# A change to a kernel

A Trainium2 kernel in Tile. Each change is traced through the code before it is run; then its result is given, and at the end why.

## The inputs

From the reference program:

~~~python
D_MODEL = 2048
BATCH = 1
SEQ = 128
DEPTH = 1
DEC_BATCH = 1
DEC_SEQ = 256
PAST_LEN = 128
GRID_W = 64
N_HEADS_A = 16
HEAD_DIM_A = 64
WIDTH_A = N_HEADS_A * HEAD_DIM_A
NA_ROWS = 8
NA_COLS = 16
N_GROUPS_B = 8
GROUP_DIM_B = 128
WIDTH_B = N_GROUPS_B * GROUP_DIM_B
CHUNK = 128
MIX_WIDTH = WIDTH_A + WIDTH_B
IN_WIDTH = 3 * WIDTH_A + 2 * WIDTH_B
D_FF = 5632
N_MOD = 9
EPS = 1e-6
Q_BLOCK = 128
NEG_INF = -1e30
kernel_name = "hybrid_natten_gmlp_macaron_prefix_dit"
_first_inputs = setup_inputs
_narrow_inputs = setup_inputs
~~~

The reference program's inputs, by name, type and shape:

~~~text
x_prompt: float32 [1, 128, 2048]
x_sample: float32 [1, 256, 2048]
cache_k: float32 [1, 1, 128, 16, 64]
cache_v: float32 [1, 1, 128, 16, 64]
c: float32 [1, 2048]
c_ctx: float32 [2048]
w_ada: float32 [1, 2048, 18432]
b_ada: float32 [1, 18432]
ffn1_norm: float32 [1, 2048]
ffn1_w_gate: float32 [1, 2048, 5632]
ffn1_w_up: float32 [1, 2048, 5632]
ffn1_w_down: float32 [1, 5632, 2048]
mix_norm: float32 [1, 2048]
w_in: float32 [1, 2048, 5120]
rpb: float32 [1, 16, 15, 31]
gmlp_norm: float32 [1, 1024]
w_s: float32 [1, 8, 128, 128]
b_s: float32 [1, 8, 128]
out_norm_a: float32 [1, 1024]
out_norm_b: float32 [1, 1024]
w_out: float32 [1, 2048, 2048]
ffn2_norm: float32 [1, 2048]
ffn2_w_gate: float32 [1, 2048, 5632]
ffn2_w_up: float32 [1, 2048, 5632]
ffn2_w_down: float32 [1, 5632, 2048]
final_norm: float32 [2048]
~~~

## The kernel

This version passes the check below. Parts that the changes do not touch are left out, as marked.

~~~python
from collections import deque
from contextlib import ExitStack
import concourse.bass as bass
import concourse.tile as tile
from concourse import mybir
from concourse.masks import make_identity
F32 = mybir.dt.float32
F32R = mybir.dt.float32r
BF16 = mybir.dt.bfloat16
AF = mybir.ActivationFunctionType
ALU = mybir.AluOpType
AX = mybir.AxisListType
P = 128
D = 2048
KT = D // P
T = 384
TC = 128
FF = 5632
NFF = FF // P
NMOD = 9
HD = 64
CW = 512
CK = 4
NRAW = 3
NWP = 4
NADA = 2
EPS = 1e-6
GRID_W = 64
WIN = 16
NEG = -1e30
QUARTERS = (6, 6, 6, 4)
G0 = QUARTERS[0]
SEGS = ((0, TC), (TC, T))
TS = T + 2
BLOCKS = ((0, 2), (2, 4), (4, 6), (6, 8), (8, 12), (12, 16))
NPE = 0
ADA_UNITS = tuple(((0, k0, k1), (1, k0, k1)) for k0, k1 in BLOCKS) + ((tuple((2, k, k + 4) for k in range(0, NPE, 4)),) if NPE else ())
ADA_AFTER = (1,) * (28 + NPE)
NSEL = 4
KSL = (0, 0, 0, 6)
SPILL = (10, 14, 20, 26)
LATE = 6
SP0 = 46
ACTD = 2
NREST = 15
SP = (4, 228, 15, 4)
C_BADA = 0
C_G1 = C_BADA + NMOD * KT
C_GM = C_G1 + KT
C_G2 = C_GM + KT
C_GF = C_G2 + KT
C_NA = C_GF + KT
C_NB = C_NA + 8
C_NG = C_NB + 8
C_MASK = C_NG + 8
C_SEL = C_MASK + GRID_W
NPAR = C_SEL + NSEL
MIX_ORDER = (("qk", 0), ("v", 0), ("qk", 1), ("v", 1), ("qk", 2), ("qk", 3),
             ("vg", 0), ("u", 0), ("vg", 1), ("u", 1))
def stage_halves(st):
    k0, k1 = BLOCKS[st]
    pairs = [(g, k) for g in range(G0) for k in range(k0, k1)]
    return [pairs[i:i + 2] for i in range(0, len(pairs), 2)]
def plan():
    kinds, pieces = [], []
    wh = 0
    def take_a():
        pieces.append((len(kinds), None))
        kinds.append("A")
    def take_w():
        nonlocal wh
        if wh % 2 == 0:
            kinds.append("W")
            take_w.chunk = len(kinds) - 1
        pieces.append((take_w.chunk, wh % 2))
        wh += 1
# ... lines 77 to 93 left out
class Kernel:
    def __init__(self, ctx, tc, a):
        self.ctx, self.tc, self.nc, self.a = ctx, tc, tc.nc, a
    def setup(self):
        tc, nc, ctx, a = self.tc, self.nc, self.ctx, self.a
        self.main = ctx.enter_context(tc.tile_pool(name="main", bufs=1))
        self.rot = ctx.enter_context(tc.tile_pool(name="rot", bufs=2))
        self.wp = ctx.enter_context(tc.tile_pool(name="wp", bufs=NWP))
        self.acc = ctx.enter_context(tc.tile_pool(name="acc", bufs=5, space=bass.MemoryType.PSUM))
        self.mp = ctx.enter_context(tc.tile_pool(name="mp", bufs=3, space=bass.MemoryType.PSUM))
        self.dram = ctx.enter_context(tc.tile_pool(name="spill", bufs=1, space=bass.MemoryType.DRAM))
        self.par = self.tile1([P, NPAR], "par")
        self.ones = self.tile1([P, P], "ones")
        nc.vector.memset(self.ones, 1.0 / 1024.0)
# ... lines 108 to 115 left out
        self.x = [xall[:, k, :] for k in range(KT)]
        self.hh = self.tile1([P, KT, TS], "hh", F32R)
        self.hl = self.tile1([P, KT, TS], "hl", F32R)
        self.m = [self.tile1([P, KT, 2], f"m{j}") for j in range(NMOD)]
        self.s = self.tile1([P, KT, 2], "s")
        self.kinds, self.pieces = plan()
        self.order = {k: [i for i, x in enumerate(self.kinds) if x == k] for k in "WA"}
        self.issued = {"W": 0, "A": 0}
        self.freed = {"W": 0, "A": 0}
        self.next_split = 0
        self.pos = 0
        self.slot = 0
        self.at = {}
        self.late = True
        self.wide = False
        self.defer = deque()
        self.room = 2
        self.raw = {}
        self.split = {}
        self.bg = deque()
        self.lag = None
    def later(self, slot, fn):
        self.at.setdefault(max(slot, self.slot), []).append(fn)
    def tile1(self, shape, name, dt=F32):
        return self.main.tile(shape, dt, tag=name, name=name)
    def tmp(self, tag, shape=(P, T), pool=None, bufs=None):
        pool = pool or self.rot
        return pool.tile(list(shape), F32, tag=tag, name=tag, bufs=bufs)
    def bank(self, u=0):
        if u == 3 and self.wide:
            return self.misc()
        return self.acc.tile([P, CW], F32, tag="acc", name="acc")
    def misc(self):
        return self.mp.tile([P, CW], F32, tag="mp", name="mp")
    def pump(self):
        nc = self.nc
        room = {"W": self.room, "A": NADA}
        while True:
            can = [self.order[k][n] for k, n in self.issued.items()
                   if n < min(len(self.order[k]), self.freed[k] + room[k])]
            if not can:
                return
            c = min(can)
            k = self.kinds[c]
            if k == "A":
                raw = self.start.tile([P, CK * CW], F32, tag="rawa", name="rawa", bufs=NADA)
                src = self.a["wada_s"][self.issued[k]]
            else:
                raw = self.wp.tile([P, CK * CW], F32, tag="raw", name="raw", bufs=NRAW)
                src = self.a["ws"][self.issued[k]]
            (nc.gpsimd if k == "A" and self.issued[k] >= 6 else nc.sync).dma_start(out=raw, in_=src)
            self.raw[c] = raw
            self.issued[k] += 1
    def first_loads(self):
        nc = self.nc
        na = 2 * BLOCKS[0][1]
        xin = lambda k, n: nc.sync.dma_start(out=self.xall[:, k:k + n, :], in_=self.a["xT"][:, k:k + n, :])
        cols = CK * CW
        order = self.order["A"][:na - 1] + [self.order["W"][0], self.order["A"][na - 1]]
        for c in order:
            k = self.kinds[c]
            i = self.issued[k]
            if k == "A" and i < NADA:
                raw = self.start.tile([P, cols], F32, tag="rawa", name="rawa", bufs=NADA)
            else:
                raw = self.wp.tile([P, cols], F32, tag="raw", name="raw", bufs=NRAW)
            self.raw[c] = raw
            self.issued[k] += 1
            src = self.a["wada_s" if k == "A" else "ws"][i]
            if k == "W":
                w_raw, w_src = raw, src
                nc.sync.dma_start(out=raw[:, 0:1024], in_=src[:, 0:1024])
            elif i < na - 1:
                nc.sync.dma_start(out=raw, in_=src)
                if i == 1:
                    nc.sync.dma_start(out=self.par, in_=self.a["par"])
                    xin(0, 2)
            else:
                for c0 in range(0, cols, 512):
                    nc.sync.dma_start(out=raw[:, c0:c0 + 512], in_=src[:, c0:c0 + 512])
                nc.sync.dma_start(out=w_raw[:, 1024:cols], in_=w_src[:, 1024:cols])
                self.lent = set(self.order["A"][NADA:na])
        self.freed["A"] = na - NADA
        self.freed["W"] = NADA - na
    def ahead(self, n=NWP):
        nc = self.nc
        while len(self.split) < n and self.next_split < len(self.pieces):
            c, half = self.pieces[self.next_split]
            if half is not None:
                if c not in self.raw:
                    break
                src = self.raw[c][:, half * 1024:(half + 1) * 1024]
                hi = self.wp.tile([P, 1024], F32R, tag="whi", name="whi")
                lo = self.wp.tile([P, 1024], F32R, tag="wlo", name="wlo")
                nc.scalar.copy(hi, src)
                nc.vector.tensor_sub(lo, src, hi.bitcast(F32))
                self.split[self.next_split] = (hi, lo)
                if half == 1:
                    self.done(c)
            self.next_split += 1
    def done(self, c):
        del self.raw[c]
        self.freed["W" if c in self.lent else self.kinds[c]] += 1
        self.pump()
    def half(self):
        if not self.late or self.pos not in self.split:
            self.ahead()
        self.lagged()
        c, half = self.pieces[self.pos]
        assert half is not None
        parts = self.split.pop(self.pos)
        self.pos += 1
        for fn in self.at.pop(self.slot, ()):
            fn()
        self.slot += 1
        if self.bg:
            self.bg.popleft()()
        return parts
    def three(self, bank, wh, wl, xh, xl, first, last, n):
        nc = self.nc
        o, xh, xl = bank[:, :n], xh[:, :n], xl[:, :n]
        nc.tensor.matmul(o, lhsT=wl, rhs=xh, start=first, stop=False)
        nc.tensor.matmul(o, lhsT=wh, rhs=xl, start=False, stop=False)
        nc.tensor.matmul(o, lhsT=wh, rhs=xh, start=False, stop=last)
    def prod_w(self, banks, xs, kts, first, last, after=None, n=T):
        hi, lo = self.half()
        for u in range(4):
            for kk, kt in enumerate(kts):
                w0 = kk * CW + u * P
                self.three(banks[u], hi[:, w0:w0 + P], lo[:, w0:w0 + P], *xs(kt),
                           first and kk == 0, last and kk == 1, n)
            if last and after is not None:
                after(u)
    def prod_x(self, banks, xs, kts, first, last, after=None):
        nc = self.nc
        hi, lo = self.half()
# ... lines 252 to 262 left out
    def h_of(self, kt):
        return self.hh[:, kt, :], self.hl[:, kt, :]
    def ada_rows(self):
        nc = self.nc
        ct = self.tmp("ct", (P, KT, 2), bufs=1)
        nc.sync.dma_start(out=ct, in_=self.a["cT"])
        self.csil = self.start.tile([P, KT, 30 + NSEL], F32, tag="csil", name="csil", bufs=1)
        nc.vector.memset(self.csil, 0.0)
        nc.scalar.activation(self.csil[:, :, NSEL - 2:NSEL], ct, AF.Silu)
    def ada_chunk(self):
# ... lines 273 to 280 left out
        cols = nk * P
# ... lines 282 to 284 left out
        raw = self.raw[c]
# ... lines 286 to 296 left out
        sb = self.start.tile([P, CW], F32, tag="adasb", name="adasb", bufs=1)
# ... lines 298 to 301 left out
    def ada_unit(self, sb, unit, nk):
# ... lines 303 to 310 left out
        for part, (j, k0, k1) in enumerate(unit):
# ... lines 312 to 314 left out
        if j == 1:
# ... lines 316 to 319 left out
            else:
                self.shift_cols(k0, k1)
                self.make_raw(*range(k0, k1))
    def settle(self):
        while self.defer:
            self.defer.popleft()()
    def scales(self, j, cg, k0=0, k1=KT):
        nc = self.nc
        g = self.par[:, cg + k0:cg + k1]
        nc.vector.scalar_tensor_tensor(
            out=self.s[:, k0:k1, :], in0=self.m[j + 1][:, k0:k1, :], scalar=1.0,
            in1=g.rearrange("p (a b) -> p a b", b=1).to_broadcast([P, k1 - k0, 2]),
            op0=ALU.add, op1=ALU.mult)
        self.shift = self.m[j]
    def csb_load(self, kh, slot):
        nc = self.nc
        def load():
            self.csb = self.ada.tile([P, 2, 1024], F32, tag="csb", name="csb", bufs=1)
            src = self.a["crow"]
            nc.gpsimd.dma_start(out=self.csb, in_=bass.AP(tensor=src.tensor, offset=src.offset + kh * 1024,
                                                        ap=[[0, P], [D, 2], [1, 1024]]))
        def act():
            nc.scalar.activation(self.csb, self.csb, AF.Silu)
        self.later(slot, load)
        self.later(slot + ACTD, act)
    def ada_queue(self, seq, more=False):
        self.aq = list(seq)
        self.aq_dma = self.aq_done = 0
        self.aw = {}
        if not more:
            self.seen = {}
    def ada_pump(self):
        while self.aq_dma < min(self.aq_done + 3, len(self.aq)):
            j, kt, kh = self.aq[self.aq_dma]
            t = self.ada.tile([P, 1024], F32, tag="adaw", name="adaw", bufs=3)
            self.nc.gpsimd.dma_start(out=t, in_=self.a["wada_t"][j - 2, kt, kh])
            self.aw[self.aq_dma] = t
            self.aq_dma += 1
    def ada_tile(self):
        nc = self.nc
        if self.aq_done >= len(self.aq):
            return
        self.ada_pump()
        j, kt, kh = self.aq[self.aq_done]
        t = self.aw.pop(self.aq_done)
        for v in range(2):
            acc = self.m[j][:, kt, v:v + 1]
            init = acc if (j, kt) in self.seen else self.par[:, C_BADA + j * KT + kt:C_BADA + j * KT + kt + 1]
            scr = self.ada.tile([P, 1024], BF16, tag="scr", name="scr", bufs=1)
            nc.vector.tensor_tensor_reduce(out=scr, in0=t, in1=self.csb[:, v, :], scale=1.0, scalar=init,
# ... lines 370 to 372 left out
    def half_gate(self, j):
        self.nc.vector.tensor_scalar_mul(self.m[j], self.m[j], 0.5)
    def square(self, src):
        sq = self.tmp("sq", (P, TS))[:, :T]
        self.nc.scalar.square(sq, src)
        return sq
    def square_in(self, ssq, src, first):
        if first:
            self.nc.scalar.square(ssq, src)
        else:
            sq = self.square(src)
            self.nc.vector.tensor_add(ssq, ssq, sq)
    def grown(self, kt, ssq, raw, settle=True):
        if raw:
            self.raw_hi(kt)
# ... lines 388 to 390 left out
        def rest():
            if raw:
                self.raw_lo(kt)
            if kt:
                self.nc.vector.tensor_add(ssq, ssq, sq)
# ... lines 396 to 398 left out
    def rstd(self, sums, width):
        b = self.misc()
        self.nc.tensor.matmul(b[:, :T], lhsT=self.ones, rhs=sums, start=True, stop=True)
        return self.root(b, width)
    def root(self, b, width):
        nc = self.nc
        f = 1024.0 / width
        y, v, t, rs = self.tmp("sq", (P, TS))[:, :T], self.tmp("sq", (P, TS))[:, :T], self.tmp("t"), self.tmp("rs")
        nc.scalar.activation(y, b[:, :T], AF.Abs_reciprocal_sqrt, bias=self.eps, scale=f)
        nc.scalar.activation(v, b[:, :T], AF.Identity, bias=self.half_eps, scale=-0.5 * f)
        nc.vector.tensor_mul(t, y, y)
        nc.vector.tensor_mul(t, t, v)
        nc.vector.scalar_tensor_tensor(out=rs, in0=t, scalar=1.5, in1=y, op0=ALU.add, op1=ALU.mult)
        return rs
    def shift_cols(self, k0=0, k1=KT):
        nc = self.nc
        nc.scalar.copy(self.hh[:, k0:k1, T:TS], self.shift[:, k0:k1, :])
        nc.vector.tensor_sub(self.hl[:, k0:k1, T:TS], self.shift[:, k0:k1, :],
                             self.hh.bitcast(F32)[:, k0:k1, T:TS])
    def raw_hi(self, kt):
        nc = self.nc
        for v, (a, b) in enumerate(SEGS):
            nc.scalar.activation(self.hh[:, kt, a:b], self.x[kt][:, a:b], AF.Copy, scale=self.s[:, kt, v:v + 1])
    def raw_lo(self, kt):
        nc = self.nc
        for v, (a, b) in enumerate(SEGS):
            nc.vector.scalar_tensor_tensor(out=self.hl[:, kt, a:b], in0=self.x[kt][:, a:b],
                                           scalar=self.s[:, kt, v:v + 1], in1=self.hh.bitcast(F32)[:, kt, a:b],
                                           op0=ALU.mult, op1=ALU.subtract)
    def make_raw(self, *kts):
        for kt in kts:
            self.raw_hi(kt)
        for kt in kts:
            self.raw_lo(kt)
    def make_h(self, rs, *kts):
        for k in range(0, len(kts), 2):
            self.make_h_parts(self.make_h_norm(rs, *kts[k:k + 2]))
    def make_h_norm(self, rs, *kts):
        nc = self.nc
        pair = [(kt, self.tmp("t")) for kt in kts]
        for kt, t in pair:
            for v, (a, b) in enumerate(SEGS):
                nc.vector.scalar_tensor_tensor(out=t[:, a:b], in0=self.x[kt][:, a:b],
                                               scalar=self.s[:, kt, v:v + 1], in1=rs[:, a:b],
                                               op0=ALU.mult, op1=ALU.mult)
        return pair
    def make_h_parts(self, pair):
        nc = self.nc
        hf = self.hh.bitcast(F32)
        for kt, t in pair:
            for v, (a, b) in enumerate(SEGS):
                nc.scalar.activation(self.hh[:, kt, a:b], t[:, a:b], AF.Identity,
                                     bias=self.shift[:, kt, v:v + 1])
        for kt, t in pair:
            for v, (a, b) in enumerate(SEGS):
                nc.vector.scalar_tensor_tensor(out=self.hl[:, kt, a:b], in0=t[:, a:b],
                                               scalar=self.shift[:, kt, v:v + 1], in1=hf[:, kt, a:b],
                                               op0=ALU.add, op1=ALU.subtract)
    def make_h_later(self, rs, *kts):
        pair = self.make_h_norm(rs, *kts)
        self.later(self.slot + 1, lambda: self.make_h_parts(pair))
    def raw_out(self, src, rs):
        nc = self.nc
        t = self.tmp("t")
        nc.vector.tensor_mul(t, src[:, :T], rs)
        c = self.tmp("c", (P, 2))
        nc.vector.tensor_copy(c, src[:, T:TS])
        return t, c
    def glu(self, gi, u, src, rs=None, c=None):
# ... lines 468 to 472 left out
        if u % 2 == 0:
            self.lagged()
            self.sil = self.ffn.tile([P, T], F32, tag="sil", name="sil", bufs=2)
# ... lines 476 to 491 left out
    def lagged(self):
        if self.lag is not None:
            self.lag()
            self.lag = None
    def first_group(self, ssq, after):
        banks = [self.bank(u) for u in range(4)]
        rs = None
        for hf in range(8):
            self.prod_w(banks, self.h_of, (2 * hf, 2 * hf + 1), hf == 0, hf == 7,
                        lambda u: after(u, banks[u], rs), n=TS)
            if hf == 2:
                rs = self.rstd(ssq, float(D))
            if hf >= 4:
                self.make_h(rs, 2 * hf - 8, 2 * hf - 7)
        for i in range(4):
            self.later(self.slot + i, lambda kt=8 + 2 * i: self.make_h(rs, kt, kt + 1))
    def group_gu(self, gi):
        banks = [self.bank(u) for u in range(4)]
        for hf in range(8):
            self.prod_w(banks, self.h_of, (2 * hf, 2 * hf + 1), hf == 0, hf == 7,
                        lambda u: self.glu(gi, u, banks[u][:, :T]))
    def add_x(self, kt, src, gate):
        nc = self.nc
        for v, (a, b) in enumerate(SEGS):
            nc.vector.scalar_tensor_tensor(out=self.x[kt][:, a:b], in0=src[:, a:b], scalar=gate[:, kt, v:v + 1],
                                           in1=self.x[kt][:, a:b], op0=ALU.mult, op1=ALU.add)
    def put_y(self, kt, src, first):
        if first:
            self.nc.scalar.copy(self.x[kt], src[:, :T])
        else:
            self.nc.vector.tensor_add(self.x[kt], self.x[kt], src[:, :T])
    def join(self, ng, src, gate):
        free = range(2 * ng, 2 * G0)
        tiles = {}
        def load(kt):
            f = free[kt // 2 % len(free)]
            t = self.ffn.tile([P, TS], F32, tag=("gh", "gl")[kt % 2] + str(f), name="xo")
            self.nc.sync.dma_start(out=t[:, :T], in_=src[:, kt, :])
            tiles[kt] = t
        def add(kt):
            t = tiles.pop(kt)
            for v, (a, b) in enumerate(SEGS):
                self.nc.scalar.mul(self.x[kt][:, a:b], self.x[kt][:, a:b], gate[:, kt, v:v + 1])
            self.nc.vector.tensor_add(self.x[kt], self.x[kt], t[:, :T])
            if kt + 2 * len(free) < KT:
                load(kt + 2 * len(free))
        for kt in range(2 * len(free)):
            self.later(self.slot, lambda kt=kt: load(kt))
        for kt in range(KT):
            self.later(self.slot + 8 + 3 * kt // 2, lambda kt=kt: add(kt))
    def down(self, ng, gate, ssq, raw=False, first=False, final=False):
        nc = self.nc
        nch = ng // 2
# ... lines 545 to 549 left out
            def after(u):
                kt = 4 * dg + u
                if ssq is None:
                    self.put_y(kt, banks[u], first)
                else:
                    self.add_x(kt, banks[u], gate)
                    if final and kt >= KT - 2:
                        self.last_sum(kt, ssq)
                    else:
                        self.grown(kt, ssq, raw)
# ... lines 560 to 575 left out
        self.rs = self.root(bank, float(D))
    def open_ffn(self, st):
        self.ffn = st.enter_context(self.tc.tile_pool(name="ffn", bufs=1))
    def g_tile(self, f):
        self.gh[f] = self.ffn.tile([P, TS], F32R, tag=f"gh{f}", name=f"gh{f}")
        self.gl[f] = self.ffn.tile([P, TS], F32R, tag=f"gl{f}", name=f"gl{f}")
    def g_tiles(self):
        self.gh, self.gl = {}, {}
        for f in range(2 * G0):
            self.g_tile(f)
    def first_quarter_staged(self):
# ... lines 587 to 589 left out
        def after(st, g, u, bank):
            f = 2 * g + u // 2
            src = bank[:, :TS]
            if st == 0:
                tag = ("gh", "gl")[u % 2] + str(f)
                parts[f, u % 2] = self.ffn.tile([P, TS], F32, tag=tag, name="part_" + tag)
                if u % 2:
                    nc.vector.tensor_copy(parts[f, u % 2], src)
                else:
                    nc.scalar.copy(parts[f, u % 2], src)
                return
            part = parts[f, u % 2]
            if st < last:
                nc.vector.tensor_add(part, part, src)
                if st == last - 1:
                    nc.gpsimd.tensor_tensor(out=part[:, :T], in0=part[:, :T], in1=self.rs, op=ALU.mult)
                    def shifted():
                        for v, (a, b) in enumerate(SEGS):
                            nc.scalar.activation(part[:, a:b], part[:, a:b], AF.Identity,
                                                 bias=part[:, T + v:T + v + 1])
                    self.later(self.slot + 1, shifted)
                return
            tot = self.tmp("sq", (P, TS))[:, :T]
            nc.vector.tensor_add(tot, part[:, :T], src[:, :T])
            if u % 2 == 1:
                self.g_tile(f)
            self.glu(g, u, tot)
        slot = 0
        banks = {}
        for st, (k0, k1) in enumerate(BLOCKS):
            for pairs in stage_halves(st):
                hi, lo = self.half()
                order = [(kk, u) for kk in range(2) for u in range(4)]
                if k1 - k0 > 1:
                    order.sort(key=lambda o: o[1])
                if slot == 0:
                    for kk, u in order:
                        if kk == 0:
                            banks[pairs[0][0], u] = self.bank(u)
                    for w, x, i in ((hi, self.hh, 0), (hi, self.hl, 1), (lo, self.hh, 2)):
                        for kk, u in order:
                            w0 = kk * CW + u * P
                            nc.tensor.matmul(banks[pairs[0][0], u][:, :TS], lhsT=w[:, w0:w0 + P],
                                             rhs=x[:, kk, :], start=i == 0 and kk == 0, stop=i == 2 and kk == 1)
                    for u in range(4):
                        after(st, pairs[0][0], u, banks.pop((pairs[0][0], u)))
                    order = []
                for kk, u in order:
                    g, kt = pairs[kk]
                    if kt == k0:
                        banks[g, u] = self.bank(u)
                    w0 = kk * CW + u * P
                    self.three(banks[g, u], hi[:, w0:w0 + P], lo[:, w0:w0 + P], *self.h_of(kt),
                               kt == k0, kt == k1 - 1, TS if st < last else T)
                    if kt == k1 - 1:
                        after(st, g, u, banks.pop((g, u)))
                if slot < LATE:
                    self.ahead()
                self.settle()
                for _ in range(ADA_AFTER[slot] if slot < len(ADA_AFTER) else 0):
                    self.ada_chunk()
                slot += 1
    def open_mix(self, st):
        self.mix = st.enter_context(self.tc.tile_pool(name="mix", bufs=1))
    def mt(self, tag, shape, bufs=1):
        return self.mix.tile(list(shape), F32, tag=tag, name=tag, bufs=bufs)
    def group_qk(self, i, ssq=None):
        nc = self.nc
        qt = self.mt("qT", (P, 2, T), 2)
        kt_ = self.mt("kT", (P, 2, CW), 2)
        self.qT[i], self.kT[i] = qt, kt_
        self.later(self.slot + KSL[i], lambda: nc.sync.dma_start(
            out=kt_[:, :, T:CW], in_=self.a["ckT"][:, 2 * i:2 * i + 2, :]))
        def after(u, bank, rs=None):
            if rs is None:
                if u < 2:
                    nc.scalar.mul(qt[:, u, :], bank[:, :T], HD ** -0.5)
                else:
                    nc.vector.tensor_copy(kt_[:, u - 2, 0:T], bank[:, :T])
                return
            t, c = self.raw_out(bank, rs)
            if u < 2:
                nc.vector.tensor_scalar_mul(c, c, HD ** -0.5)
            for v, (a, b) in enumerate(SEGS):
                nc.scalar.activation(qt[:, u, a:b] if u < 2 else kt_[:, u - 2, a:b], t[:, a:b], AF.Identity,
                                     bias=c[:, v:v + 1], scale=HD ** -0.5 if u < 2 else 1.0)
# ... lines 676 to 692 left out
        def after(tt):
            for e in range(2):
                nc.scalar.copy(vs[e][:, tt, :], banks[tt][:, 256 * e:256 * (e + 1)])
# ... lines 696 to 700 left out
    def att_bias(self, pair, e):
        nc = self.nc
        mask = self.par[:, C_MASK:C_MASK + GRID_W].rearrange("p (a b) -> p a b", a=1).to_broadcast([P, 8, GRID_W])
        b = self.mt("bias", (P, 2, 256), 3)
        nc.sync.dma_start(out=b, in_=self.a["bias"][2 * pair + e])
        bv = b.rearrange("p a (r k) -> p (a r) k", k=GRID_W)
        nc.gpsimd.tensor_tensor(out=bv, in0=bv, in1=mask, op=ALU.add)
        self.bias[(pair, e)] = b
# ... lines 709 to 774 left out
    def att_ct(self):
        nc = self.nc
        pt = self.mt("pTc", (P, 2, TC), 2)
        b = self.misc()
        for e in range(2):
            nc.tensor.transpose(b[:, e * TC:(e + 1) * TC], self.SC[:, e, :], self.ident)
        nc.vector.tensor_copy(pt, b[:, 0:2 * TC].rearrange("p (a b) -> p a b", a=2))
        self.PTC = pt
# ... lines 783 to 799 left out
    def queue_att(self, i):
        for pr in range(2):
            self.bg += [lambda pr=pr: self.att_c(i, pr), lambda pr=pr: self.att_s(i, pr, 0),
                        lambda pr=pr: self.att_s(i, pr, 1), self.att_ct, lambda: self.att_t(0),
                        lambda: self.att_t(1), lambda pr=pr: self.att_v(i, pr)]
# ... lines 805 to 808 left out
        st = self.mt("st", (P, 2, 12), 2)
        def after(tt):
            nc.scalar.activation(vg[:, tt, :], banks[tt], AF.Gelu_apprx_tanh)
            for g in range(4):
                sq = self.tmp("sq", (P, TS))
                seg = vg[:, tt, g * P:(g + 1) * P]
                nc.vector.tensor_tensor_reduce(out=sq[:, 0:P], in0=seg, in1=seg, scale=1.0, scalar=0.0,
                                               op0=ALU.mult, op1=ALU.add,
                                               accum_out=st[:, 0, 4 * tt + g:4 * tt + g + 1])
        for hf in range(8):
            self.prod_x(banks, self.h_of, (2 * hf, 2 * hf + 1), hf == 0, hf == 7, after)
        def norm():
            v, y, t = (self.mt(n, (P, 12), 2) for n in ("n0", "n1", "n2"))
            nc.scalar.activation(y, st[:, 0, :], AF.Abs_reciprocal_sqrt, bias=self.eps, scale=1.0 / P)
            nc.vector.tensor_scalar(out=v, in0=st[:, 0, :], scalar1=1.0 / P, scalar2=EPS, op0=ALU.mult, op1=ALU.add)
            nc.vector.tensor_mul(t, y, y)
            nc.vector.scalar_tensor_tensor(out=t, in0=v, scalar=-0.5, in1=t, op0=ALU.mult, op1=ALU.mult)
            nc.vector.scalar_tensor_tensor(out=st[:, 1, :], in0=t, scalar=1.5, in1=y, op0=ALU.add, op1=ALU.mult)
            for tt in range(3):
                for g in range(4):
                    seg = vg[:, tt, g * P:(g + 1) * P]
                    nc.vector.tensor_scalar_mul(seg, seg, st[:, 1, 4 * tt + g:4 * tt + g + 1])
        def gate(g):
            gg = 4 * j + g
            b = self.misc()
            for tt in range(3):
                nc.tensor.matmul(b[:, tt * P:(tt + 1) * P], lhsT=vg[:, tt, g * P:(g + 1) * P],
                                 rhs=self.wsT[:, gg, :], start=True, stop=True)
            bs = self.bs[:, gg, :].rearrange("p (a b) -> p a b", a=1).to_broadcast([P, 3, P])
            nc.vector.scalar_tensor_tensor(out=self.x[8 + gg].rearrange("p (a b) -> p a b", a=3),
                                           in0=b[:, :T].rearrange("p (a b) -> p a b", a=3),
                                           scalar=self.par[:, C_NG + gg:C_NG + gg + 1], in1=bs,
                                           op0=ALU.mult, op1=ALU.add)
# ... lines 842 to 849 left out
        def after(u):
            gg = 4 * j + u
            t = self.tmp("t")
            nc.scalar.activation(t, banks[u][:, :T], AF.Gelu_apprx_tanh)
            nc.vector.tensor_mul(self.x[8 + gg], self.x[8 + gg], t)
            self.settle()
            self.defer.append(lambda: self.square_in(self.ssb, self.x[8 + gg], gg == 0))
            if u == 3:
                self.settle()
# ... lines 859 to 861 left out
    def out_h(self, rs, *kts):
        nc = self.nc
        ts = [(kt, self.tmp("t"), self.par[:, C_NA + kt:C_NA + kt + 1]) for kt in kts]
        for kt, t, g in ts:
            nc.vector.tensor_mul(t, self.x[kt], rs)
        for kt, t, g in ts:
            nc.scalar.activation(self.hh[:, kt, :T], t, AF.Copy, scale=g)
        for kt, t, g in ts:
            nc.vector.scalar_tensor_tensor(out=self.hl[:, kt, :T], in0=t, scalar=g,
                                           in1=self.hh.bitcast(F32)[:, kt, :T],
                                           op0=ALU.mult, op1=ALU.subtract)
    def mixer(self, ssq):
        nc, a = self.nc, self.a
        self.qT, self.kT, self.V, self.S, self.PT, self.bias = {}, {}, {}, {}, {}, {}
# ... lines 876 to 878 left out
        src = a["bs"]
        nc.sync.dma_start(out=self.bs, in_=bass.AP(tensor=src.tensor, offset=src.offset, ap=[[0, P], [P, 8], [1, P]]))
        keep = self.dram.tile([P, KT, T], F32, tag="keep", name="keep")
        self.keep = keep
        for k, sl in zip(range(0, KT, 4), SPILL):
# ... lines 884 to 898 left out
                def late(hf):
                    if j == 0:
                        return
                    if hf == 2:
                        assert not self.bg
                        self.rsa = self.rstd(self.ssa, 1024.0)
                    if hf in (3, 4, 5, 6):
                        self.out_h(self.rsa, 2 * hf - 6, 2 * hf - 5)
                    if hf in (5, 7):
                        self.x_back(2 * hf - 10)
# ... lines 909 to 913 left out
    def x_back(self, k):
        self.nc.sync.dma_start(out=self.xall[:, k:k + 4, :], in_=self.keep[:, k:k + 4, :])
    def mixer_tail(self, hf):
        if hf == 0:
            self.rsb = self.rstd(self.ssb, 1024.0)
        elif hf < 3:
            for kt in (4 + 4 * hf, 6 + 4 * hf):
                self.out_h(self.rsb, kt, kt + 1)
            if hf == 2:
                self.x_back(8)
                self.x_back(12)
    def w_out(self, gate, ssq):
        for dg in range(4):
# ... lines 927 to 930 left out
            def after(u):
                kt = 4 * dg + u
                self.add_x(kt, banks[u], gate)
                self.grown(kt, ssq, False)
# ... lines 935 to 941 left out
            self.nc.sync.dma_start(out=self.keep[:, 4 * dg:4 * dg + 4, :], in_=self.xall[:, 4 * dg:4 * dg + 4, :])
    def spread(self, runs, first, end):
        gap = ACTD + 2
        gaps = [0 if kh is None else gap for _, kh in runs]
        slots = [sl for sl in range(first, end) if sl not in self.ends]
        width = (len(slots) - sum(gaps)) / sum(n for n, _ in runs)
        pos = 0.0
        for (n, kh), g in zip(runs, gaps):
            if kh is not None:
                self.csb_load(kh, slots[int(pos) + 1])
            pos += g
            for i in range(n):
                self.later(slots[int(pos + i * width)], self.ada_tile)
            pos += n * width
    def run(self):
# ... lines 957 to 966 left out
        for n in groups:
            first += n
            self.ends.add(first - 1)
        self.ada_n = 0
        self.units = deque(ADA_UNITS)
        with ExitStack() as st:
            self.open_ffn(st)
            st0 = ExitStack()
            self.start = st0.enter_context(self.tc.tile_pool(name="start", bufs=1))
            self.ada_rows()
            self.first_loads()
            xin = lambda k, n=4: nc.sync.dma_start(out=self.xall[:, k:k + n, :], in_=a["xT"][:, k:k + n, :])
            self.gh, self.gl = {}, {}
            for _ in range(2 * BLOCKS[0][1] - 1):
                self.ada_chunk()
            self.ahead(1)
            self.ada_chunk()
            self.settle()
            self.ahead(2)
            self.pump()
            xin(2, 2)
            self.later(8, lambda: setattr(self, "room", NRAW))
            ssq = self.tmp("ssq")
            def squares(k):
                for kt in range(k, k + 4):
                    self.square_in(ssq, self.x[kt], kt == 0)
            def norm():
                self.rs = self.rstd(ssq, float(D))
            for k, sl in ((4, 6), (8, 12), (12, 18)):
                self.later(sl, lambda k=k: xin(k))
            for k, sl in ((0, 9), (4, 12), (8, 16), (12, 22)):
                self.later(sl, lambda k=k: squares(k))
            self.later(24, norm)
            one = [(2, k) for k in range(NPE, KT)] + [(j, k) for j in (3, 4) for k in range(KT)]
            two = [(j, k) for j in (5, 6, 7) for k in range(KT)]
            nrest = NREST
            self.ada_queue([(j, k, 0) for j, k in one] + [(j, k, 1) for j, k in one + two]
                           + [(j, k, 0) for j, k in two[:-nrest]])
            def switch():
                assert not self.units
                st0.close()
                self.ada = st.enter_context(self.tc.tile_pool(name="ada", bufs=1))
                self.wide = True
            self.later(31 + NPE, switch)
            n1, n2, n3, n4 = SP
            self.spread(((n1, 0),), SP0, 58)
            self.spread(((len(one) - n1, None), (len(one + two), 1), (len(two) - nrest - n3 - n4, 0)), 58, n2)
            if n3:
                self.spread(((n3, None),), n2, 249)
            if n4:
                self.spread(((n4, None),), 249, 264)
            self.later(LATE, lambda: setattr(self, "late", False))
            self.first_quarter_staged()
            for kt in range(0, BLOCKS[-1][0], 2):
                self.later(self.slot + kt, lambda kt=kt: self.make_h_later(self.rs, kt, kt + 1))
            self.down(QUARTERS[0], self.m[2], None, first=True)
            for qi, n in enumerate(QUARTERS[1:]):
                lastq = qi == len(QUARTERS) - 2
                if lastq:
                    self.half_gate(2)
                    self.join(n, a["xT"], self.m[2])
                for g in range(n):
                    self.group_gu(g)
                if lastq:
                    self.scales(3, C_GM)
                    ssq = self.tmp("ssq")
                self.down(n, self.m[2], ssq if lastq else None, raw=lastq)
# ... lines 1034 to 1040 left out
        with ExitStack() as st:
            self.ada = st.enter_context(self.tc.tile_pool(name="ada", bufs=1))
# ... lines 1043 to 1064 left out
            for k, n in ((0, 1), (1, 1)) + tuple((k, 2) for k in range(2, KT - 2, 2)) + ((KT - 2, 1), (KT - 1, 1)):
# ... lines 1066 to 1069 left out
                nc.sync.dma_start(out=a["out_y"][:, k:k + n, :], in_=self.xall[:, k:k + n, :])
def chunks(w, cols):
    import numpy as np
    parts = np.concatenate([w[:, c] for c in cols], axis=1)
    r, n = parts.shape
    k = CK * CW // n
    return parts.reshape(r // (k * P), k, P, n).transpose(0, 2, 1, 3).reshape(r // (k * P), P, CK * CW)
def layout(i):
    import numpy as np
    f = {k: np.asarray(v) for k, v in i.items()}
    f32 = np.float32
    def cols(v, n):
        return v.reshape(n, P).T
    qi = np.arange(P) % GRID_W
    ki = np.arange(GRID_W)
# ... lines 1085 to 1087 left out
    sel = (np.arange(P)[:, None] % 32 == np.arange(NSEL)[None, :]).astype(f32)
    par = np.concatenate([
        cols(f["b_ada"][0], NMOD * KT), cols(f["ffn1_norm"][0], KT), cols(f["mix_norm"][0], KT),
        cols(f["ffn2_norm"][0], KT), cols(f["final_norm"], KT), cols(f["out_norm_a"][0], 8),
        cols(f["out_norm_b"][0], 8), cols(f["gmlp_norm"][0], 8), mask, sel], axis=1)
    x = np.concatenate([f["x_prompt"][0], f["x_sample"][0]], axis=0)
    xT = x.T.reshape(KT, P, T).transpose(1, 0, 2)
    crow = np.stack([f["c_ctx"], f["c"][0]])
    cT = crow.T.reshape(KT, P, 2).transpose(1, 0, 2)
    wa = f["w_ada"][0]
    wada_s = []
    for j, k0, k1 in (part for unit in ADA_UNITS for part in unit):
        wada_s.append(chunks(wa, [slice(j * D + k0 * P, j * D + k1 * P)]))
    wada_s = np.concatenate(wada_s)
    wada_t = wa[:, 2 * D:].T.reshape(NMOD - 2, KT, P, 2, 1024).transpose(0, 1, 3, 2, 4)
    def gu(n, gi):
        cs = []
        for ff in (2 * gi, 2 * gi + 1):
            for w in ("w_gate", "w_up"):
                cs.append(f[f"{n}_{w}"][0][:, ff * P:(ff + 1) * P])
        return chunks(np.concatenate(cs, axis=1), [slice(0, CW)])
    def ffn(n, staged):
        res = []
        g0 = 0
        wd = f[f"{n}_w_down"][0]
        for qi_, ng in enumerate(QUARTERS):
            gs = [gu(n, g0 + g) for g in range(ng)]
            blocks = []
            if qi_ == 0 and staged:
                for st in range(len(BLOCKS)):
                    bs = [gs[g][k // CK, :, k % CK * CW:(k % CK + 1) * CW]
                          for pairs in stage_halves(st) for g, k in pairs]
                    blocks += bs
            if qi_ == 0 and staged:
                res.append(np.stack([np.concatenate(blocks[i:i + 4], axis=1) for i in range(0, len(blocks), 4)]))
            else:
                res += gs
# ... lines 1125 to 1128 left out
    ws = ffn("ffn1", True)
    wi = f["w_in"][0]
    for kind, j in MIX_ORDER:
        if kind == "qk":
            ws.append(chunks(wi, [slice(256 * j, 256 * (j + 1)), slice(1024 + 256 * j, 1024 + 256 * (j + 1))]))
        else:
            c0 = {"v": 2048, "u": 3072, "vg": 4096}[kind] + CW * j
            ws.append(chunks(wi, [slice(c0, c0 + CW)]))
    for dg in range(4):
        ws.append(chunks(f["w_out"][0], [slice(dg * CW, (dg + 1) * CW)]))
    ws += ffn("ffn2", False)
    ws = np.concatenate(ws)
    rpb = f["rpb"][0]
    dc = np.clip(ki[None, :] - qi[:, None] + WIN - 1, 0, 2 * WIN - 2)
    prow = np.arange(P) // GRID_W
    bias = np.empty((16, P, 2, 4, GRID_W), f32)
    for qt in range(2):
        for kr in range(4):
            dr = kr - (2 * qt + prow) + 7
            bias[:, :, qt, kr, :] = rpb[:, dr[:, None], dc]
    bias = bias.reshape(16, P, 2, 256)
    ck = f["cache_k"][0, 0].reshape(P, 8, P).transpose(2, 1, 0)
    cv = f["cache_v"][0, 0].reshape(P, 1024)
    wsT = f["w_s"][0].transpose(2, 0, 1)
    arrs = dict(par=par, xT=xT, cT=cT, crow=crow, wada_s=wada_s, wada_t=wada_t, ws=ws, bias=bias,
                ckT=ck, cv=cv, wsT=wsT, bs=f["b_s"][0])
    return {k: np.ascontiguousarray(v) for k, v in arrs.items()}
_OUTS = {"out_y": (P, KT, T), "out_k": (P, 8, TC), "out_v": (TC, 1024)}
def kernel(**inputs):
    import numpy as _np
    import concourse.bacc as _bacc
    from concourse.bass_utils import run_bass_kernel_spmd as _run
    arrays = layout(inputs)
    nc = _bacc.Bacc("TRN2", target_bir_lowering=False, num_devices=1)
    args = {}
    for name, v in arrays.items():
        args[name] = nc.dram_tensor(name, v.shape, mybir.dt.from_np(v.dtype), kind="ExternalInput").ap()
    for name, shape in _OUTS.items():
        args[name] = nc.dram_tensor(name, shape, F32, kind="ExternalOutput").ap()
    with tile.TileContext(nc) as tc:
        with ExitStack() as ctx:
            k = Kernel(ctx, tc, args)
            with tc.manual_schedule():
                k.run()
    r = _run(nc, [arrays], core_ids=[0]).results[0]
    y = r["out_y"].transpose(2, 1, 0).reshape(T, D)
    kk = r["out_k"].transpose(2, 1, 0).reshape(1, 1, TC, 16, HD)
    vv = r["out_v"].reshape(1, 1, TC, 16, HD)
    return (_np.ascontiguousarray(y[None, :TC]), _np.ascontiguousarray(y[None, TC:]),
            _np.ascontiguousarray(kk), _np.ascontiguousarray(vv))
~~~

## The check

Each version is built for the chip and then run in the instruction-level simulator with its race detector on. The run must end, and the outputs must be finite and agree with the reference within bounds. A version can fail by a data race, a semaphore race, a deadlock, NaN or inf, wrong values, a read of memory that it has not written, or a refusal by the build. The simulator fills memory that was never written with NaN and refuses most reads of bytes that still belong to an earlier tile. Tile gives a tile its slot at its first write; tiles of one tag take their slots in the order in which the code first writes them, while other ready work may be reordered; a deadlock over slots is found when the kernel is built. The race detector takes semaphore waits and drains, with what follows from them, as order. Queue order serves between TensorE's matmuls and transposes, except in the row-tile case below; on another engine it does not order a compute instruction's write after an earlier compute instruction's read, whatever the distance. It also counts as data races, when nothing orders them, two engines on one PSUM bank and 32-partition quadrant, reads included; two matmuls from different row tiles of one tiling mode into one bank and quadrant; and two Pool instructions in which different Q7 cores both read or both write the same 16 partitions, the cores being counted from each operand's start partition. A wait on an engine's compute instruction covers its earlier compute instructions. Most reads of SBUF or PSUM bytes last written under another tensor's name are refused, padding included.

## Change 1, to the kernel above

~~~diff
--- before.py
+++ after.py
@@ -32,10 +32,11 @@
 G0 = QUARTERS[0]
 SEGS = ((0, TC), (TC, T))
 TS = T + 2
-BLOCKS = ((0, 2), (2, 4), (4, 6), (6, 8), (8, 12), (12, 16))
-NPE = 0
-ADA_UNITS = tuple(((0, k0, k1), (1, k0, k1)) for k0, k1 in BLOCKS) + ((tuple((2, k, k + 4) for k in range(0, NPE, 4)),) if NPE else ())
-ADA_AFTER = (1,) * (28 + NPE)
+BLOCKS = ((0, 2), (2, 4), (4, 8), (8, 12), (12, 16))
+UNITS = ((0, 2), (2, 4), (4, 6), (6, 8), (8, 12))
+EK = 12
+ADA_UNITS = tuple(((0, k0, k1), (1, k0, k1)) for k0, k1 in UNITS)
+ADA_AFTER = (1,) * 20
 NSEL = 4
 KSL = (0, 0, 0, 6)
 SPILL = (10, 14, 20, 26)
@@ -43,6 +44,9 @@
 SP0 = 46
 ACTD = 2
 NREST = 15
+EARLY_CSB = (8, 19)
+EARLY = (11, 12, 13, 14, 15, 16, 17, 18, 22, 23, 24, 25, 26, 28, 30, 32)
+EARLY_END = 34
 SP = (4, 228, 15, 4)
 C_BADA = 0
 C_G1 = C_BADA + NMOD * KT
@@ -122,6 +126,8 @@
         self.order = {k: [i for i, x in enumerate(self.kinds) if x == k] for k in "WA"}
         self.issued = {"W": 0, "A": 0}
         self.freed = {"W": 0, "A": 0}
+        self.free = deque(range(NRAW))
+        self.buf = {}
         self.next_split = 0
         self.pos = 0
         self.slot = 0
@@ -152,7 +158,7 @@
         room = {"W": self.room, "A": NADA}
         while True:
             can = [self.order[k][n] for k, n in self.issued.items()
-                   if n < min(len(self.order[k]), self.freed[k] + room[k])]
+                   if n < min(len(self.order[k]), self.freed[k] + room[k]) and (k == "A" or self.free)]
             if not can:
                 return
             c = min(can)
@@ -161,11 +167,15 @@
                 raw = self.start.tile([P, CK * CW], F32, tag="rawa", name="rawa", bufs=NADA)
                 src = self.a["wada_s"][self.issued[k]]
             else:
-                raw = self.wp.tile([P, CK * CW], F32, tag="raw", name="raw", bufs=NRAW)
+                raw = self.raw_buf(c)
                 src = self.a["ws"][self.issued[k]]
             (nc.gpsimd if k == "A" and self.issued[k] >= 6 else nc.sync).dma_start(out=raw, in_=src)
             self.raw[c] = raw
             self.issued[k] += 1
+    def raw_buf(self, c):
+        i = self.free.popleft()
+        self.buf[c] = i
+        return self.wp.tile([P, CK * CW], F32, tag=f"raw{i}", name="raw", bufs=1)
     def first_loads(self):
         nc = self.nc
         na = 2 * BLOCKS[0][1]
@@ -178,7 +188,7 @@
             if k == "A" and i < NADA:
                 raw = self.start.tile([P, cols], F32, tag="rawa", name="rawa", bufs=NADA)
             else:
-                raw = self.wp.tile([P, cols], F32, tag="raw", name="raw", bufs=NRAW)
+                raw = self.raw_buf(c)
             self.raw[c] = raw
             self.issued[k] += 1
             src = self.a["wada_s" if k == "A" else "ws"][i]
@@ -196,7 +206,6 @@
                 nc.sync.dma_start(out=w_raw[:, 1024:cols], in_=w_src[:, 1024:cols])
                 self.lent = set(self.order["A"][NADA:na])
         self.freed["A"] = na - NADA
-        self.freed["W"] = NADA - na
     def ahead(self, n=NWP):
         nc = self.nc
         while len(self.split) < n and self.next_split < len(self.pieces):
@@ -208,14 +217,19 @@
                 hi = self.wp.tile([P, 1024], F32R, tag="whi", name="whi")
                 lo = self.wp.tile([P, 1024], F32R, tag="wlo", name="wlo")
                 nc.scalar.copy(hi, src)
-                nc.vector.tensor_sub(lo, src, hi.bitcast(F32))
+                eng = nc.gpsimd if 8 <= self.slot < EARLY_END and self.next_split % 2 else nc.vector
+                eng.tensor_tensor(out=lo, in0=src, in1=hi.bitcast(F32), op=ALU.subtract)
                 self.split[self.next_split] = (hi, lo)
                 if half == 1:
                     self.done(c)
             self.next_split += 1
     def done(self, c):
         del self.raw[c]
-        self.freed["W" if c in self.lent else self.kinds[c]] += 1
+        k = self.kinds[c]
+        if c in self.buf:
+            self.free.append(self.buf.pop(c))
+        if c not in self.lent:
+            self.freed[k] += 1
         self.pump()
     def half(self):
         if not self.late or self.pos not in self.split:
@@ -342,6 +356,51 @@
             nc.scalar.activation(self.csb, self.csb, AF.Silu)
         self.later(slot, load)
         self.later(slot + ACTD, act)
+    def early(self):
+        nc = self.nc
+        st = ExitStack()
+        pool = st.enter_context(self.tc.tile_pool(name="early", bufs=1))
+        tiles = [pool.tile([P, 1024], F32, tag=f"eadaw{i}", name="eadaw") for i in range(2)]
+        scr = pool.tile([P, 1024], BF16, tag="escr", name="escr")
+        self.early_pool = st
+        seq = [(j, k, kh) for kh in range(2) for k in range(EK, KT) for j in range(2)]
+        def load(i):
+            if i < len(seq):
+                j, k, kh = seq[i]
+                nc.gpsimd.dma_start(out=tiles[i % 2], in_=self.a["wada_e"][j, k - EK, kh])
+        def vectors(kh):
+            if kh == 0:
+                self.ecsb = self.raw_buf("csb")
+                load(0)
+                load(1)
+            src = self.a["crow"]
+            nc.gpsimd.dma_start(out=self.ecsb.rearrange("p (a b) -> p a b", a=2),
+                                in_=bass.AP(tensor=src.tensor, offset=src.offset + kh * 1024,
+                                            ap=[[0, P], [D, 2], [1, 1024]]))
+        def act(q):
+            piece = self.ecsb[:, 512 * q:512 * (q + 1)]
+            nc.scalar.activation(piece, piece, AF.Silu)
+        def tile_of(i):
+            j, k, kh = seq[i]
+            for v in range(2):
+                acc = self.m[j][:, k, v:v + 1]
+                init = acc if kh else self.par[:, C_BADA + j * KT + k:C_BADA + j * KT + k + 1]
+                nc.vector.tensor_tensor_reduce(out=scr, in0=tiles[i % 2], in1=self.ecsb[:, 1024 * v:1024 * (v + 1)],
+                                               scale=1.0, scalar=init, op0=ALU.mult, op1=ALU.add, accum_out=acc)
+            load(i + 2)
+        def end():
+            self.free.append(self.buf.pop("csb"))
+            self.room = NRAW
+            self.scales(0, C_G1, EK, KT)
+            self.make_h_later(self.rs, EK, EK + 1)
+            self.later(self.slot + 1, lambda: self.make_h(self.rs, EK + 2, EK + 3))
+        for kh in range(2):
+            self.later(EARLY_CSB[kh], lambda kh=kh: vectors(kh))
+            for q in range(4):
+                self.later(EARLY_CSB[kh] + 1 + q // 2, lambda q=q: act(q))
+        for i, sl in enumerate(EARLY):
+            self.later(sl, lambda i=i: tile_of(i))
+        self.later(EARLY_END, end)
     def ada_queue(self, seq, more=False):
         self.aq = list(seq)
         self.aq_dma = self.aq_done = 0
@@ -634,7 +693,9 @@
                     for u in range(4):
                         after(st, pairs[0][0], u, banks.pop((pairs[0][0], u)))
                     order = []
-                for kk, u in order:
+                for at, (kk, u) in enumerate(order):
+                    if at == 4:
+                        self.settle()
                     g, kt = pairs[kk]
                     if kt == k0:
                         banks[g, u] = self.bank(u)
@@ -985,7 +1046,7 @@
             self.ahead(2)
             self.pump()
             xin(2, 2)
-            self.later(8, lambda: setattr(self, "room", NRAW))
+            self.early()
             ssq = self.tmp("ssq")
             def squares(k):
                 for kt in range(k, k + 4):
@@ -997,17 +1058,18 @@
             for k, sl in ((0, 9), (4, 12), (8, 16), (12, 22)):
                 self.later(sl, lambda k=k: squares(k))
             self.later(24, norm)
-            one = [(2, k) for k in range(NPE, KT)] + [(j, k) for j in (3, 4) for k in range(KT)]
+            one = [(2, k) for k in range(KT)] + [(j, k) for j in (3, 4) for k in range(KT)]
             two = [(j, k) for j in (5, 6, 7) for k in range(KT)]
             nrest = NREST
             self.ada_queue([(j, k, 0) for j, k in one] + [(j, k, 1) for j, k in one + two]
                            + [(j, k, 0) for j, k in two[:-nrest]])
             def switch():
                 assert not self.units
+                self.early_pool.close()
                 st0.close()
                 self.ada = st.enter_context(self.tc.tile_pool(name="ada", bufs=1))
                 self.wide = True
-            self.later(31 + NPE, switch)
+            self.later(36, switch)
             n1, n2, n3, n4 = SP
             self.spread(((n1, 0),), SP0, 58)
             self.spread(((len(one) - n1, None), (len(one + two), 1), (len(two) - nrest - n3 - n4, 0)), 58, n2)
@@ -1099,6 +1161,7 @@
     for j, k0, k1 in (part for unit in ADA_UNITS for part in unit):
         wada_s.append(chunks(wa, [slice(j * D + k0 * P, j * D + k1 * P)]))
     wada_s = np.concatenate(wada_s)
+    wada_e = wa[:, :2 * D].T.reshape(2, KT, P, 2, 1024)[:, EK:].transpose(0, 1, 3, 2, 4)
     wada_t = wa[:, 2 * D:].T.reshape(NMOD - 2, KT, P, 2, 1024).transpose(0, 1, 3, 2, 4)
     def gu(n, gi):
         cs = []
@@ -1150,7 +1213,7 @@
     ck = f["cache_k"][0, 0].reshape(P, 8, P).transpose(2, 1, 0)
     cv = f["cache_v"][0, 0].reshape(P, 1024)
     wsT = f["w_s"][0].transpose(2, 0, 1)
-    arrs = dict(par=par, xT=xT, cT=cT, crow=crow, wada_s=wada_s, wada_t=wada_t, ws=ws, bias=bias,
+    arrs = dict(par=par, xT=xT, cT=cT, crow=crow, wada_s=wada_s, wada_t=wada_t, wada_e=wada_e, ws=ws, bias=bias,
                 ckT=ck, cv=cv, wsT=wsT, bs=f["b_s"][0])
     return {k: np.ascontiguousarray(v) for k, v in arrs.items()}
 _OUTS = {"out_y": (P, KT, T), "out_k": (P, 8, TC), "out_v": (TC, 1024)}
@@ -1159,7 +1222,7 @@
     import concourse.bacc as _bacc
     from concourse.bass_utils import run_bass_kernel_spmd as _run
     arrays = layout(inputs)
-    nc = _bacc.Bacc("TRN2", target_bir_lowering=False, num_devices=1)
+    nc = _bacc.Bacc("TRN2", target_bir_lowering=False, num_devices=1, dynamic_dma_scratch_size=4096)
     args = {}
     for name, v in arrays.items():
         args[name] = nc.dram_tensor(name, v.shape, mybir.dt.from_np(v.dtype), kind="ExternalInput").ap()
~~~

### Trace

1. The diff in order.
- Constants: `BLOCKS` has five stages, `UNITS` five units up to k=12, `ADA_AFTER = (1,) * 20`, and new `EK`, `EARLY_CSB`, `EARLY`, `EARLY_END`.
- `setup`: `self.free` and `self.buf` track three raw buffers.
- `pump`, `raw_buf`, `first_loads`, `done`: tag `raw` with three bufs becomes tags `raw0..2` with `bufs=1`. `freed["W"]` now starts at 0, and lent chunks return only a buffer.
- `ahead`: some `lo` subtractions go to Pool for slots 8 to 33.
- `early`: new pool with `eadaw0`, `eadaw1` and `escr`, plus a borrowed raw buffer for the silu vectors. It writes `m[0]`, `m[1]` at k=12..15.
- Staged loop: a `settle` at the fifth product.
- `run`: `room` is no longer raised at slot 8, and `switch` moves from 31 to 36.
- `layout`: new `wada_e`. Build: DMA scratch size 4096.

2. Do slots and weights still line up? `stage_halves` gives 6·(k1−k0)/2 halves: 6, 6, 12, 12, 12, total 48, as 6+6+6+6+12+12 gave. Stages begin at slots 0, 6, 12, 24, 36. `layout` builds its blocks with the same function, so order agrees. The body of `plan` is left out.

3. Is the number of ada chunks right? A two-k part has 256 columns, so one chunk holds 8 k-tiles and the part takes 2. A unit of two parts takes 4. Unit (8, 12) takes 4 per part, 8 in all. The total is 4·4+8 = 24. The run calls 3, then 1, then 20 after slots 0..19. That is exact.

4. Are raw halves ready in time? Unit (2,4) ends after slot 3 and is read at 6. Unit (4,6) ends after 7 and unit (6,8) after 11. Slot 12 reads k=4,5; slot 13 reads k=6,7. If the last chunk leaves its work in `defer`, the settle in slot 12 emits it before slot 13. Unit (8,12) ends after 19 and is read at 24; x for it is loaded by slot 12. The branch inside `if j == 1` is partly left out, so its condition cannot be judged.

5. Does the mid-loop settle break an accumulation? Before `switch` the open group is in `acc` banks. `misc` takes other banks. The Trainium skill's PSUM page says a first matmul clears bits only in its own bank and the quadrants it writes. Two live tiles do not share a bank. Slot 0 sets `order = []`, so its special path is untouched.

6. Can the raw buffers run out? `first_loads` gives A2 buffer 0, W0 buffer 1, A3 buffer 2; `free` is empty. `freed["A"]` = 2 and 4 are issued, so 4 < 2+2 is false until A0 is done. W has issued 1, freed 0: allowed by count, barred by `self.free`. Done(A2) frees 0 and W1 takes it. Done(A3) frees 2; W has 2 outstanding against room 2, so it stays free. Slot 8 then calls `raw_buf("csb")`: three buffers minus at most two W leaves one. `popleft` on an empty deque cannot happen.

7. Does W starve while room is 2? Chunks n and n+1 are held. When half 1 of n is split, `done` increments `freed["W"]`, returns the buffer and pumps n+2. So the next chunk is always in `self.raw` before its half. At slot 34 `end` returns "csb" and sets room 3, matching three buffers.

8. Could a `bufs=1` raw tag deadlock? A buffer index is reissued only after `done`. In `ahead`, both readers of the last half are emitted before `done`. The csb buffer is returned at 34, after its last reader at 32. The call inside `ada_chunk` is left out. For printed uses, the release depends only on earlier instructions.

9. Trip through `early`. `seq` has 2·4·2 = 16 items, matching 16 entries of `EARLY`.
- Slot 8: load(0), load(1), crow half 0. Silu pieces at 9, 9, 10, 10 cover 0..2047.
- Item 0 at slot 11 reads `tiles[0]` (j=0, k=12, kh=0), then load(2) overwrites it. Tile puts the wait on the Vector reads.
- Item 7 at slot 18 ends kh=0. Slot 19 rewrites `ecsb` afterwards; silu at 20, 20, 21, 21; item 8 at 22.
- Item 15 at slot 32; load(17) does nothing.
Every byte of `ecsb` and of the weight tiles is written under its own name before reading. kh=0 starts from the bias, kh=1 from `acc`, so no accumulator is read unwritten.

10. Are indices in `wada_e` right? The transpose reshapes to (j, k, p, kh, 1024); the slice leaves four k, and the transposition gives (2,4,2,128,1024). `[j, k - EK, kh]` is [128,1024]. The crow view [v, 1024] at offset kh·1024 is the same contraction half. Bias columns `C_BADA + j*KT + k` match.

11. Is h for k=12..15 ready at slot 36? x arrives from slot 18, squares at 22, `rs` at 24, and `m` is complete at 32. Slot 34 runs `scales(0, C_G1, 12, 16)` and norms 12, 13 into two `t` tiles. Slot 35 first runs their parts, then `make_h` for 14, 15. Between them no printed `t` allocation falls, so the two bufs do not trap a live pair. Stage 4 multiplies only T columns, and the shift columns of `part` carry k<12 only. No shift is counted twice.

12. Do stages over `rs` move? `st == last - 1` is stage 3, slots 24..35, and the first finishing group is in slot 25. `norm` ran at 24. The definition of `last` is left out.

13. Pool lifetime and order. `early` opens after `start` and closes first. `switch` at 36 follows the last use at 32 and the last chunk at 19. The `ada` pool is first used from slot 47. `self.wide` becoming true later only leaves u=3 on `acc` for a few groups; four live banks of five still suffice.

14. Space. `early` adds 4096·2+2048 = 10240 bytes. The `start` pool has 16384+2176+2048 = 20608, plus any unseen tiles; the two make 30848, against 22528 for `ada`. The peak of this region rises by 8320, while the scratch shrinks by 12288. Does the smaller scratch hold the descriptors? The crow copy has 256 runs, about 16 per engine, and a 4096-byte ring line holds 256 descriptors of 16 bytes. The Trainium skill's DMA page gives the 16-byte size; it does not give the builder's own check.

15. Pool operands. The new subtraction has SBUF inputs and output, all starting at partition 0, so each Q7 core keeps its own 16 partitions. The output is float32r on Pool, where printed Pool arithmetic wrote only F32. The Trainium skill does not say that this is barred. Both inputs are float32, so the value matches the Vector form; Scalar's `hi` and TensorE's use of `wlo` are ordered by Tile's semaphores.

16. Weighing. No printed line yields a fault. The riskiest new access is the borrowed raw buffer, closed by `room` staying 2 until `end` appends it. The remaining doubt is the hidden branch in `ada_unit`, the float32r output on Pool and the smaller scratch. The forecast is a pass.

Verdict before the run: it passes the check (chance of passing: 79 in 100).

### Result

The version passed the check. It also gave the right result on a Trainium2 chip.

## Why change 1 passed

A near version deadlocked:

~~~text
DeadlockException: Deadlock detected!
Tile t_1859 (needed by I-1861, InstTensorScalarPtr from kernel.py::498) is waiting for a slot of tag 't' (without tag= or offset=, a tile's tag is its name) of pool 'rot' (bufs=2); all of that tag's slots are held by t_1821, t_1822.
Tile raw_1927 (needed by I-1928, InstDMACopy from kernel.py::172) is waiting for a slot of tag 'raw0' of pool 'wp' (bufs=1); all of that tag's slots are held by raw_1738.
If the tiles on a line above must be live at the same time, raise bufs= for their tag or give some of them another tag.
  line 1228, in kernel: with tile.TileContext(nc) as tc:
~~~

From that version to this one:

~~~diff
--- before.py
+++ after.py
@@ -359,7 +359,9 @@
     def early(self):
         nc = self.nc
-        hi, lo = (t[:, EK:KT, :].rearrange("p a b -> p (a b)") for t in (self.hh, self.hl))
-        tiles = [t.bitcast(F32)[:, 0:1024] for t in (hi, lo)]
-        scr = hi.bitcast(F32)[:, 1024:1536].bitcast(BF16)
+        st = ExitStack()
+        pool = st.enter_context(self.tc.tile_pool(name="early", bufs=1))
+        tiles = [pool.tile([P, 1024], F32, tag=f"eadaw{i}", name="eadaw") for i in range(2)]
+        scr = pool.tile([P, 1024], BF16, tag="escr", name="escr")
+        self.early_pool = st
         seq = [(j, k, kh) for kh in range(2) for k in range(EK, KT) for j in range(2)]
         def load(i):
@@ -392,4 +394,5 @@
             self.scales(0, C_G1, EK, KT)
             self.make_h_later(self.rs, EK, EK + 1)
+            self.later(self.slot + 1, lambda: self.make_h(self.rs, EK + 2, EK + 3))
         for kh in range(2):
             self.later(EARLY_CSB[kh], lambda kh=kh: vectors(kh))
@@ -399,5 +402,4 @@
             self.later(sl, lambda i=i: tile_of(i))
         self.later(EARLY_END, end)
-        self.later(EARLY_END + 1, lambda: self.make_h(self.rs, EK + 2, EK + 3))
     def ada_queue(self, seq, more=False):
         self.aq = list(seq)
@@ -1064,4 +1066,5 @@
             def switch():
                 assert not self.units
+                self.early_pool.close()
                 st0.close()
                 self.ada = st.enter_context(self.tc.tile_pool(name="ada", bufs=1))
@@ -1220,5 +1223,5 @@
     from concourse.bass_utils import run_bass_kernel_spmd as _run
     arrays = layout(inputs)
-    nc = _bacc.Bacc("TRN2", target_bir_lowering=False, num_devices=1)
+    nc = _bacc.Bacc("TRN2", target_bir_lowering=False, num_devices=1, dynamic_dma_scratch_size=4096)
     args = {}
     for name, v in arrays.items():
~~~

The easiest place to break is slot 35, where two pairs of `t` tiles meet in `rot` with `bufs=2`. At slot 34 `end` calls `make_h_later(self.rs, EK, EK + 1)`. Its `make_h_norm` writes two `t` tiles, and their last readers, `make_h_parts`, are appended to slot 35. Only then does `end` append `make_h(self.rs, EK + 2, EK + 3)`. `half` runs a slot's list in order, so both tiles are read for the last time before two more are written.

The near version registered `self.later(EARLY_END + 1, ...)` during setup. That entry stood ahead of the parts appended at slot 34, so k=14 and 15 asked for `t` while 12 and 13 still held both slots and their readers came later in code order. The message fits: `t_1859` waits, held by `t_1821` and `t_1822`, which are likely the pair for 12 and 13. The `raw0` line is likely downstream of that block.

The rule comes from the check's text, the message and the kernel's `tc.manual_schedule()`: tiles of one tag are first written in code order, a slot is free only after its holder's last use, and each engine issues its instructions in the order written. The place of the `early` tiles (views of `hh` and `hl` against an own pool) and the scratch size also differ between the versions, but the message names neither. The near version never reached a chip; this one gave the right result there.

The trace in hindsight. The forecast was right. Step 11 decided it: "Slot 35 first runs their parts, then `make_h` for 14, 15" is exactly the order that the near version reversed, and the two `t` bufs are counted there. The last step nevertheless named the borrowed raw buffer as the riskiest access; the near run points to step 11 instead. The recounts hold: 48 halves, 24 ada chunks, 16 early items, 30848 against 22528 bytes. Steps 2, 4, 8 and 12 left doubts on unprinted lines of `plan`, `ada_unit`, `ada_chunk` and `last`. Steps 14 and 15 left the 4096-byte scratch and the float32r output on Pool open. The pass and the chip run settle these for this kernel.

To carry over. When callbacks queued per slot share a tag with few bufs, list each slot's callbacks in the order they are registered, setup-time ones first, and check that the last readers of the held tiles come before the next first writes of that tag.
